# A change to a kernel

A Trainium2 kernel in Tile. Each change is traced through the code before it is run; then its result is given, and at the end why.

## The reference

~~~python
import numpy as np
def setup_inputs():
    batch, heads, seq, dim = 8, 8, 512, 64
    return {
        "q": np.random.randn(batch, heads, seq, dim).astype(np.float32),
        "k": np.random.randn(batch, heads, seq, dim).astype(np.float32),
    }
def reference(q: np.ndarray, k: np.ndarray) -> np.ndarray:
    scale = 1.0 / np.sqrt(q.shape[-1])
    return (np.einsum('bhqd,bhkd->bhqk', q, k) * scale).astype(np.float32)
import numpy as _np_drawn
_drawn = setup_inputs
def setup_inputs():
    _np_drawn.random.seed(56809997)
    return _drawn()
~~~

## The kernel

This version passes the check below.

~~~python
from contextlib import ExitStack
import concourse.bass as bass
import concourse.tile as tile
from concourse import bass_utils, mybir
from concourse._compat import with_exitstack
from concourse.masks import make_identity
@with_exitstack
def kernel_body(
    ctx: ExitStack,
    tc: tile.TileContext,
    q: bass.AP,
    k: bass.AP,
    out: bass.AP,
):
    nc = tc.nc
    B, H, S, D = q.shape
    scale = 1.0 / (D ** 0.5)
    P = 128
    UNITS = B // 2
    N = H
    M = P // (2 * H)
    R = S // M
    J = R // 2
    RO = 8
    U = S // RO
    JP = J // 2
    JJ = J // RO // 2
    W = 8
    IW = W // JJ
    TILES = N // 2
    f32 = mybir.dt.float32
    bf16 = mybir.dt.bfloat16
    q_r = q.rearrange("(v b) g (m j) d -> v (b g m) (j d)", b=2, j=R)
    k_r = k.rearrange("(v b) g (m j) d -> v (b g m) (j d)", b=2, j=R)
    out_r = out.rearrange("(v b) (t x h) (u i) k -> v (b t) (h u) x (i k)", b=2, x=2, h=2, i=RO)
    consts = ctx.enter_context(tc.tile_pool(name="consts", bufs=1))
    big_pool = ctx.enter_context(tc.tile_pool(name="big", bufs=3))
    bf_pool = ctx.enter_context(tc.tile_pool(name="bf", bufs=6))
    t_pool = ctx.enter_context(tc.tile_pool(name="t", bufs=2))
    tpsum_pool = ctx.enter_context(tc.tile_pool(name="tpsum", bufs=2, space=bass.MemoryType.PSUM))
    psum_pool = ctx.enter_context(tc.tile_pool(name="psum", bufs=2, space=bass.MemoryType.PSUM))
    pinned = tc.keep_in_program_order
    n_evac = 0
    n_tp = 0
    def evacuate(dst, src):
        nonlocal n_evac
        if n_evac % 2 == 0:
            pinned(nc.scalar.mul(out=dst, in_=src, mul=scale))
        else:
            pinned(nc.vector.tensor_scalar(out=dst, in0=src, scalar1=scale, scalar2=None,
                                           op0=mybir.AluOpType.mult))
        n_evac += 1
    def half(h):
        return slice(h * D, (h + 1) * D)
    def words(ap):
        return ap.bitcast(f32)
    def load_and_cast(v):
        xf = big_pool.tile([P, 2, 2, J * D], f32, name="big")
        both = []
        for x, src in enumerate((k_r, q_r)):
            nc.sync.dma_start(out=xf[:, x], in_=src[v].rearrange("p (s c) -> p s c", s=2))
        for x in range(2):
            xb = bf_pool.tile([P, JP, 2, D, 2], bf16, name="xb")
            wide = (1, RO)[x]
            for s in range(2):
                pinned(nc.gpsimd.tensor_copy(
                    out=xb[:, :, s].rearrange("p (g i) d e -> p g e i d", i=wide),
                    in_=xf[:, x, s].rearrange("p (g e i d) -> p g e i d", e=2, i=wide, d=D)))
            both.append(words(xb.rearrange("p j s d e -> p j (s d e)")))
        return both
    def rearrange(tp, pattern, dst):
        nonlocal n_tp
        copy = (nc.vector.tensor_copy, nc.scalar.copy)[n_tp % 2]
        n_tp += 1
        for s in range(2):
            src = tp[half(s)].rearrange(pattern, n=N, h=2)
            for h in range(2):
                pinned(copy(out=dst(s, h), in_=src[:, h]))
                yield
    def transpose(v, kb, qb):
        kT = t_pool.tile([P, N, M, 2, J], bf16, name="kT")
        qz = qzs[v % 2]
        ts[v] = (kT, qz)
        kw = words(kT)
        qw = words(qz)
        for j0 in range(0, JP, W):
            tp = tpsum_pool.tile([P, W, P], f32, name="tp")
            for j in range(W):
                pinned(nc.tensor.transpose(out=tp[:, j, :], identity=identity, in_=kb[:, j0 + j]))
            yield
            yield from rearrange(tp, "d j (n h m) -> d h n m j",
                                 lambda s, h: kw[half(h), :, :, s, j0:j0 + W])
        for i0 in range(0, RO, IW):
            tp = tpsum_pool.tile([P, IW, JJ, P], f32, name="tp")
            for i in range(IW):
                for jj in range(JJ):
                    pinned(nc.tensor.transpose(out=tp[:, i, jj, :], identity=identity,
                                               in_=qb[:, RO * jj + i0 + i]))
            yield
            yield from rearrange(tp, "d i jj (n h m) -> d h i n m jj",
                                 lambda s, h: qw[half(h), i0:i0 + IW, :, h * U // 2:(h + 1) * U // 2]
                                 .rearrange("d i n (m s jj) -> d s i n m jj", s=2, jj=JJ)[:, s])
    def scores(v, t):
        kT, qz = ts[v]
        o = big_pool.tile([P, 2, RO, S], f32, name="big")
        for x in range(2):
            n = 2 * t + x
            for i in range(0, RO, 2):
                ps = psum_pool.tile([P, 2, S], f32, name="ps")
                for w in range(2):
                    pinned(nc.tensor.matmul(out=ps[:, w, :], lhsT=qz[:, i + w, n, :],
                                            rhs=kT[:, n].rearrange("d m s j -> d (m s j)"),
                                            start=True, stop=True))
                evacuate(o[:, x, i:i + 2, :], ps)
                yield
        nc.sync.dma_start(out=out_r[v, t], in_=o.rearrange("p x i k -> p x (i k)"))
    def take(steps, count):
        for _ in range(count):
            next(steps, None)
    identity = consts.tile([P, P], dtype=f32)
    make_identity(nc, identity)
    qzs = [consts.tile([P, RO, N, P], bf16, name=f"qz{n}") for n in range(2)]
    for qz in qzs:
        nc.vector.memset(qz, 0.0)
    cast = [load_and_cast(v) for v in range(UNITS)]
    ts = {}
    for _ in transpose(0, *cast[0]):
        pass
    for v in range(UNITS):
        ahead = transpose(v + 1, *cast[v + 1]) if v + 1 < UNITS else iter(())
        for t in range(TILES):
            for n, _ in enumerate(scores(v, t)):
                take(ahead, 1 if v == 0 else int(n in (0, 2, 3, 5, 6)))
        for _ in ahead:
            pass
_INS = ['q', 'k']
_OUTS = [((8, 8, 512, 512), 'float32')]
def kernel(**inputs):
    import numpy as _np
    import concourse.bacc as _bacc
    import concourse.tile as _tile
    from concourse import mybir as _mybir
    from concourse.bass_utils import run_bass_kernel_spmd as _run
    nc = _bacc.Bacc("TRN2", target_bir_lowering=False, num_devices=1)
    arrays, args = {}, []
    for name in _INS:
        a = _np.ascontiguousarray(inputs[name])
        if a.dtype.kind in "iu":
            a = a.astype(_np.int64)
        arrays[f"in_{name}_dram"] = a
        args.append(nc.dram_tensor(f"in_{name}_dram", a.shape, _mybir.dt.from_np(a.dtype), kind="ExternalInput").ap())
    for i, (shape, dtype) in enumerate(_OUTS):
        dt = _mybir.dt.from_np(_np.dtype(dtype))
        args.append(nc.dram_tensor(f"out_{i}_dram", shape, dt, kind="ExternalOutput").ap())
    with _tile.TileContext(nc) as tc:
        kernel_body(tc, *args)
    r = _run(nc, [arrays], core_ids=[0])
    got = tuple(r.results[0][f"out_{i}_dram"] for i in range(len(_OUTS)))
    return got[0]
~~~

## The check

Each version is built for the chip and then run in the instruction-level simulator with its race detector on. The run must end, and the outputs must be finite and agree with the reference within bounds. A version can fail by a data race, a semaphore race, a deadlock, NaN or inf, wrong values, a read of memory that it has not written, or a refusal by the build. The simulator fills memory that was never written with NaN and refuses most reads of bytes that still belong to an earlier tile. Tile gives a tile its slot at its first write; tiles of one tag take their slots in the order in which the code first writes them, while other ready work may be reordered; a deadlock over slots is found when the kernel is built.

## Change 1, to the kernel above

~~~diff
--- before.py
+++ after.py
@@ -1,12 +1,7 @@
-from contextlib import ExitStack
 import concourse.bass as bass
 import concourse.tile as tile
 from concourse import bass_utils, mybir
-from concourse._compat import with_exitstack
-from concourse.masks import make_identity
-@with_exitstack
 def kernel_body(
-    ctx: ExitStack,
     tc: tile.TileContext,
     q: bass.AP,
     k: bass.AP,
@@ -28,111 +23,183 @@
     W = 8
     IW = W // JJ
     TILES = N // 2
+    CHUNKS = 4
+    SLOTS = 12
+    PAIRS = RO
     f32 = mybir.dt.float32
     bf16 = mybir.dt.bfloat16
+    mult = mybir.AluOpType.mult
+    names = ["ready", "room", "moved", "zeroed", "ident", "turn", "pe_act", "pe_dve",
+             "free0", "free1", "free2", "out_act", "out_dve", "staged"]
+    sem = {name: nc.alloc_semaphore(name) for name in names}
+    load_sems = [nc.alloc_semaphore(f"load{n}") for n in range(2 * UNITS)]
+    store_sems = [nc.alloc_semaphore(f"store{n}") for n in range(3)]
+    tc.close()
+    tc.compile()
     q_r = q.rearrange("(v b) g (m j) d -> v (b g m) (j d)", b=2, j=R)
     k_r = k.rearrange("(v b) g (m j) d -> v (b g m) (j d)", b=2, j=R)
-    out_r = out.rearrange("(v b) (t x h) (u i) k -> v (b t) (h u) x (i k)", b=2, x=2, h=2, i=RO)
-    consts = ctx.enter_context(tc.tile_pool(name="consts", bufs=1))
-    big_pool = ctx.enter_context(tc.tile_pool(name="big", bufs=3))
-    bf_pool = ctx.enter_context(tc.tile_pool(name="bf", bufs=6))
-    t_pool = ctx.enter_context(tc.tile_pool(name="t", bufs=2))
-    tpsum_pool = ctx.enter_context(tc.tile_pool(name="tpsum", bufs=2, space=bass.MemoryType.PSUM))
-    psum_pool = ctx.enter_context(tc.tile_pool(name="psum", bufs=2, space=bass.MemoryType.PSUM))
-    pinned = tc.keep_in_program_order
-    n_evac = 0
-    n_tp = 0
-    def evacuate(dst, src):
-        nonlocal n_evac
-        if n_evac % 2 == 0:
-            pinned(nc.scalar.mul(out=dst, in_=src, mul=scale))
-        else:
-            pinned(nc.vector.tensor_scalar(out=dst, in0=src, scalar1=scale, scalar2=None,
-                                           op0=mybir.AluOpType.mult))
-        n_evac += 1
+    out_r = out.rearrange("(v b) (t x h) (u i) k -> (v b t) (h u) x (i k)", b=2, x=2, h=2, i=RO)
+    bigs = [nc.alloc_sbuf_tensor(f"big{n}", [P, 2, RO, S], f32)[:] for n in range(3)]
+    xb = nc.alloc_sbuf_tensor("xb", [P, SLOTS * W, 2, D, 2], bf16)[:]
+    xs = nc.alloc_sbuf_tensor("xs", [P, W, 2, D, 2], bf16)[:]
+    kT = nc.alloc_sbuf_tensor("kT", [P, 2 * N, M, 2, J], bf16)[:]
+    qz = nc.alloc_sbuf_tensor("qz", [P, 2 * N, RO, P], bf16)[:]
+    identity = nc.alloc_sbuf_tensor("identity", [P, P], f32)[:]
+    tp = nc.alloc_psum_tensor("tp", [P, W, P], f32)[:]
+    pss = [nc.alloc_psum_tensor(f"ps{n}", [P, 2, S], f32)[:] for n in range(3)]
+    def words(ap):
+        return ap.bitcast(f32)
     def half(h):
         return slice(h * D, (h + 1) * D)
-    def words(ap):
-        return ap.bitcast(f32)
-    def load_and_cast(v):
-        xf = big_pool.tile([P, 2, 2, J * D], f32, name="big")
-        both = []
+    kw = words(kT)
+    qw = words(qz)
+    xw = words(xb.rearrange("p w s d e -> p w (s d e)"))
+    xsw = words(xs.rearrange("p w s d e -> p w (s d e)"))
+    keys = kT.rearrange("p n m s j -> p n (m s j)")
+    def xf(v):
+        return bigs[v % 3].rearrange("p x i k -> p (x i k)").rearrange(
+            "p (x s c) -> p x s c", x=2, s=2)
+    for v in range(UNITS):
+        if v == 3:
+            nc.sync.wait_ge(sem["staged"], 1)
         for x, src in enumerate((k_r, q_r)):
-            nc.sync.dma_start(out=xf[:, x], in_=src[v].rearrange("p (s c) -> p s c", s=2))
+            nc.sync.dma_start(out=xf(v)[:, x], in_=src[v].rearrange("p (s c) -> p s c", s=2)
+                              ).then_inc(load_sems[2 * v + x], 16)
+    def store_buffer(g):
+        return bigs[(g + 1) % 3]
+    for g in range(4 * UNITS):
+        nc.sync.wait_ge(sem["out_act"], g + 1)
+        nc.sync.wait_ge(sem["out_dve"], g + 1)
+        nc.sync.dma_start(out=out_r[g], in_=store_buffer(g).rearrange("p x i k -> p x (i k)")
+                          ).then_inc(store_sems[g % 3], 16)
+        if g >= 2 and g + 1 < 4 * UNITS:
+            nc.sync.wait_ge(store_sems[(g - 2) % 3], 16 * ((g - 2) // 3 + 1))
+            nc.sync.sem_inc(sem["room"], 1)
+    for n in range(3):
+        nc.sync.wait_ge(store_sems[n], 16 * len(range(n, 4 * UNITS, 3)))
+    nc.gpsimd.memset(identity, 0.0).then_inc(sem["ident"], 1)
+    nc.gpsimd.wait_ge(sem["ident"], 1)
+    nc.gpsimd.affine_select(out=identity, in_=identity, compare_op=mybir.AluOpType.not_equal,
+                            fill=1.0, base=0, pattern=[[-1, P]], channel_multiplier=1
+                            ).then_inc(sem["ident"], 1)
+    def fill(c):
+        if c > CHUNKS:
+            nc.gpsimd.wait_ge(sem["turn"], c)
+        w0 = c % SLOTS * W
+        nc.gpsimd.tensor_copy(out=xs.rearrange("p w s d e -> p (w s d e)"),
+                              in_=xb[:, w0:w0 + W].rearrange("p w s d e -> p (w s d e)")
+                              ).then_inc(sem["ready"], 1)
+    for v in range(UNITS):
         for x in range(2):
-            xb = bf_pool.tile([P, JP, 2, D, 2], bf16, name="xb")
-            wide = (1, RO)[x]
+            w0 = (v * CHUNKS + 2 * x) % SLOTS * W
+            nc.gpsimd.wait_ge(load_sems[2 * v + x], 16)
+            if v == 3:
+                nc.gpsimd.wait_ge(sem["turn"], CHUNKS)
             for s in range(2):
-                pinned(nc.gpsimd.tensor_copy(
-                    out=xb[:, :, s].rearrange("p (g i) d e -> p g e i d", i=wide),
-                    in_=xf[:, x, s].rearrange("p (g e i d) -> p g e i d", e=2, i=wide, d=D)))
-            both.append(words(xb.rearrange("p j s d e -> p j (s d e)")))
-        return both
-    def rearrange(tp, pattern, dst):
-        nonlocal n_tp
-        copy = (nc.vector.tensor_copy, nc.scalar.copy)[n_tp % 2]
-        n_tp += 1
-        for s in range(2):
-            src = tp[half(s)].rearrange(pattern, n=N, h=2)
-            for h in range(2):
-                pinned(copy(out=dst(s, h), in_=src[:, h]))
-                yield
-    def transpose(v, kb, qb):
-        kT = t_pool.tile([P, N, M, 2, J], bf16, name="kT")
-        qz = qzs[v % 2]
-        ts[v] = (kT, qz)
-        kw = words(kT)
-        qw = words(qz)
-        for j0 in range(0, JP, W):
-            tp = tpsum_pool.tile([P, W, P], f32, name="tp")
-            for j in range(W):
-                pinned(nc.tensor.transpose(out=tp[:, j, :], identity=identity, in_=kb[:, j0 + j]))
-            yield
-            yield from rearrange(tp, "d j (n h m) -> d h n m j",
-                                 lambda s, h: kw[half(h), :, :, s, j0:j0 + W])
-        for i0 in range(0, RO, IW):
-            tp = tpsum_pool.tile([P, IW, JJ, P], f32, name="tp")
-            for i in range(IW):
-                for jj in range(JJ):
-                    pinned(nc.tensor.transpose(out=tp[:, i, jj, :], identity=identity,
-                                               in_=qb[:, RO * jj + i0 + i]))
-            yield
-            yield from rearrange(tp, "d i jj (n h m) -> d h i n m jj",
-                                 lambda s, h: qw[half(h), i0:i0 + IW, :, h * U // 2:(h + 1) * U // 2]
-                                 .rearrange("d i n (m s jj) -> d s i n m jj", s=2, jj=JJ)[:, s])
-    def scores(v, t):
-        kT, qz = ts[v]
-        o = big_pool.tile([P, 2, RO, S], f32, name="big")
-        for x in range(2):
-            n = 2 * t + x
-            for i in range(0, RO, 2):
-                ps = psum_pool.tile([P, 2, S], f32, name="ps")
-                for w in range(2):
-                    pinned(nc.tensor.matmul(out=ps[:, w, :], lhsT=qz[:, i + w, n, :],
-                                            rhs=kT[:, n].rearrange("d m s j -> d (m s j)"),
-                                            start=True, stop=True))
-                evacuate(o[:, x, i:i + 2, :], ps)
-                yield
-        nc.sync.dma_start(out=out_r[v, t], in_=o.rearrange("p x i k -> p x (i k)"))
-    def take(steps, count):
-        for _ in range(count):
-            next(steps, None)
-    identity = consts.tile([P, P], dtype=f32)
-    make_identity(nc, identity)
-    qzs = [consts.tile([P, RO, N, P], bf16, name=f"qz{n}") for n in range(2)]
-    for qz in qzs:
-        nc.vector.memset(qz, 0.0)
-    cast = [load_and_cast(v) for v in range(UNITS)]
-    ts = {}
-    for _ in transpose(0, *cast[0]):
-        pass
-    for v in range(UNITS):
-        ahead = transpose(v + 1, *cast[v + 1]) if v + 1 < UNITS else iter(())
-        for t in range(TILES):
-            for n, _ in enumerate(scores(v, t)):
-                take(ahead, 1 if v == 0 else int(n in (0, 2, 3, 5, 6)))
-        for _ in ahead:
-            pass
+                src = xf(v)[:, x, s]
+                dst = xb[:, w0:w0 + JP, s]
+                if x == 0:
+                    src = src.rearrange("p (j e d) -> p j e d", e=2, d=D)
+                    dst = dst.rearrange("p j d e -> p j e d")
+                else:
+                    src = src.rearrange("p (j e i d) -> p j e i d", e=2, i=RO, d=D)
+                    dst = dst.rearrange("p (i j) d e -> p j e i d", i=RO)
+                cast = nc.gpsimd.tensor_copy(out=dst, in_=src)
+                if s == 1 and v == 0:
+                    cast.then_inc(sem["ready"], 2)
+        nc.gpsimd.drain().then_inc(sem["staged" if v == 0 else "room"], 1)
+        if v in (1, 2):
+            fill(CHUNKS + v - 1)
+    for c in range(CHUNKS + 2, CHUNKS * UNITS):
+        fill(c)
+    pe = nc.tensor
+    def turn(src, dst):
+        for w in range(W):
+            ins = pe.transpose(out=dst[:, w], identity=identity, in_=src[:, w])
+        ins.then_inc(sem["turn"], 1)
+    def take(name, count=1):
+        pe.wait_ge(sem[name], count).then_inc(sem[name], -count)
+    def scores(n2, p):
+        x, i = p // 4, p % 4 * 2
+        take(f"free{p % 3}")
+        ps = pss[p % 3]
+        for w in range(2):
+            ins = pe.matmul(out=ps[:, w, :],
+                            lhsT=qz[:, bass.ds(n2 + x, 1), i + w].rearrange("p n c -> p (n c)"),
+                            rhs=keys[:, bass.ds(n2 + x, 1)].rearrange("p n c -> p (n c)"),
+                            start=True, stop=True)
+        ins.then_inc(sem["pe_dve" if p % 2 else "pe_act"], 1)
+    pe.addr_align(bass.FETCH_BLOCK_INSTRUCTIONS, max_nops=0)
+    pe.wait_ge(sem["ident"], 2)
+    first = [tp] + [ps.rearrange("p w (c k) -> p (w c) k", k=P) for ps in pss]
+    for c in range(CHUNKS):
+        take("ready")
+        turn(xw[:, c * W:(c + 1) * W], first[c])
+    pe.wait_ge(sem["moved"], 4 * CHUNKS).then_inc(sem["moved"], -3 * CHUNKS)
+    for n in range(3):
+        pe.sem_inc(sem[f"free{n}"], 1)
+    with pe.Fori(0, CHUNKS * (UNITS - 1)) as g:
+        take("moved", CHUNKS)
+        take("room")
+        n2 = g % (2 * TILES) * 2
+        for p in range(3):
+            scores(n2, p)
+        take("ready")
+        turn(xsw, tp)
+        for p in range(3, PAIRS):
+            scores(n2, p)
+    take("moved", CHUNKS)
+    with pe.Fori(CHUNKS * (UNITS - 1), CHUNKS * UNITS) as g:
+        take("room")
+        n2 = g % (2 * TILES) * 2
+        for p in range(PAIRS):
+            scores(n2, p)
+    def move(copy, c, s, tile_):
+        v, t = divmod(c, CHUNKS)
+        n0 = v % 2 * N
+        h0 = t % 2 * W
+        if t < 2:
+            src = tile_[half(s)].rearrange("d j (n h m) -> d h n m j", n=N, h=2)
+        else:
+            src = tile_[half(s)].rearrange("d (i jj) (n h m) -> d h i n m jj", jj=JJ, n=N, h=2)
+            h0 = t % 2 * IW
+        for h in range(2):
+            if t < 2:
+                dst = kw[half(h), n0:n0 + N, :, s, h0:h0 + W]
+            else:
+                dst = qw[half(h), n0:n0 + N, h0:h0 + IW, h * U // 2:(h + 1) * U // 2].rearrange(
+                    "d n i (m s jj) -> d s i n m jj", s=2, jj=JJ)[:, s]
+            copy(out=dst, in_=src[:, h]).then_inc(sem["moved"], 1)
+    def evacuator(engine, copy, scaled, parity, done, drained):
+        engine.addr_align(bass.FETCH_BLOCK_INSTRUCTIONS // 2, max_nops=0)
+        if parity:
+            for v in range(2):
+                engine.memset(qz[:, v * N:(v + 1) * N], 0.0).then_inc(sem["zeroed"], 1)
+        for c in range(CHUNKS):
+            engine.wait_ge(sem["turn"], c + 1)
+            if c == 2:
+                engine.wait_ge(sem["zeroed"], 2)
+            move(copy, c, parity, first[c])
+        count = 0
+        for g in range(CHUNKS * UNITS):
+            o = store_buffer(g)
+            for p in range(parity, PAIRS, 2):
+                x, i = p // 4, p % 4 * 2
+                count += 1
+                engine.wait_ge(done, count)
+                scaled(o[:, x, i:i + 2, :], pss[p % 3]).then_inc(sem[f"free{p % 3}"], 1)
+                c = g + CHUNKS
+                if p in (1, 2) and c < CHUNKS * UNITS:
+                    engine.wait_ge(sem["turn"], c + 1)
+                    move(copy, c, parity, tp)
+            engine.drain().then_inc(drained, 1)
+    evacuator(nc.scalar, nc.scalar.copy,
+              lambda o, ps: nc.scalar.mul(out=o, in_=ps, mul=scale),
+              0, sem["pe_act"], sem["out_act"])
+    evacuator(nc.vector, nc.vector.tensor_copy,
+              lambda o, ps: nc.vector.tensor_scalar(out=o, in0=ps, scalar1=scale, scalar2=None,
+                                                    op0=mult),
+              1, sem["pe_dve"], sem["out_dve"])
 _INS = ['q', 'k']
 _OUTS = [((8, 8, 512, 512), 'float32')]
 def kernel(**inputs):
~~~

### Trace

1. Diff in order.
 - The imports and ExitStack go.
 - Tile scheduling ends with `tc.close()` and `tc.compile()`, and semaphores are allocated.
 - Pools become fixed tensors: `bigs` x3, `xb`, `xs`, `kT`, `qz`, `identity`, and `tp` and `pss` x3 in PSUM.
 - `out_r` merges v, b and t.
 - SP gets loads, stores and `room` grants.
 - GpSimd gets the identity, the casts and `fill`.
 - PE gets four first transposes and two `Fori` loops.
 - ACT and DVE get `evacuator`.

2. Constants: UNITS=4, N=8, M=8, J=32, JP=16, JJ=2, IW=4, CHUNKS=4, PAIRS=8. SBUF per partition: 3*32768 + 49152 + 4096 + 16384 + 32768 + 512 = 201216 B, 196.5 KiB against about 208 usable. PSUM: `tp` takes 2 banks and `pss` takes 6, which makes exactly 8. Everything fits.

3. Does the new q layout keep its order? The cast now writes index i*2+j through `"p (i j) d e -> p j e i d"`. Chunk 2 reads entries 0..7, so i=0..3 with jj=0..1. The old code placed `RO * jj + i0 + i` at `tp[:, i, jj]`, and the new source splits `(i jj)`, so the contents agree. k keeps its j order. `qw` is now n-major, and both the destination slice and `qz[:, ds(n2+x,1), i+w]` follow that. The destination has four free dimensions, as the passing copy's source already has, and the Trainium skill's SBUF page gives a 4-D operand layout.

4. Are the `xb` slots safe? Unit 0 uses entries 0..31, unit 1 32..63, unit 2 64..95, and unit 3 0..31 again. PE reads 0..31 in the first four transposes. The unit 3 cast waits `turn` >= 4, which those raise. `fill(12)` gives 12%12=0, the new unit 3 data, after that unit's drain. Units 1 and 2 are drained before `fill` reads them.

5. `xs`: `fill(4)` is its first write. `fill(5)` waits `turn` >= 5, meaning chunk 4 has been transposed; `fill(15)` waits 15. PE consumes one `ready` per chunk. The first casts give 2+2 for four chunks, then one per fill: 16 given, 4+12 taken. The increment rides on the s=1 cast only. Could s=0 still be running? Each core does its share in order and completion needs all cores, so s=1 complete implies s=0 complete.

6. Big buffers. Store g uses `bigs[(g+1)%3]`. g=0 takes buffer 1 after the unit 1 cast's `room`, g=1 takes buffer 2 after unit 2, and g=2 takes buffer 0 after unit 3. The unit 3 load overwrites buffer 0 only after `staged`. SP grants room for g+1 after store g-2: at g=2 it waits store 0 at 16 and frees buffer 1 for g=3. At g=14 it waits store 12 for g=15. Grants 3+13=16, takes 12+4=16. Can an SP grant stand in for a GpSimd one? SP's first grant needs `out_*` >= 3, which needs g=2 evacuated, so all three GpSimd grants are already consumed.

7. Store semaphores: stores g-2 and g+1 share one, but at the wait g+1 is not yet issued. No increments overlap.

8. `moved`: each chunk gives 2 from ACT (s=0) and 2 from DVE (s=1). The first four give 16; PE waits 16 and subtracts 12, leaving 4 for g=0. g=0 turns chunk 4, which g=1 takes, and so on; g=11 turns chunk 15, taken before the second loop. Could 4 be reached with one engine behind? Each can add only 2 until the next `turn`, which PE issues after the take. So `tp` is never overwritten early.

9. Reuse of `kT`/`qz` halves: chunk 8 is moved in g=4 into half 0, whose last matmuls are in g=3. The move waits `turn` 9, issued behind them; the TensorE page states matmuls complete in program order. g=4 takes chunk 7 before reading n2=8. In the second loop g=12..15 gives n2=8..14, unit 3's half.

10. PSUM sharing: ACT and DVE both read `tp` concurrently. Is that a collision? ACT reads partitions 0..63, DVE 64..127, hence different quadrants; the PSUM page says different quadrants of one bank run clean. Their SBUF writes differ in the s position of `kw` and `qw`, so no bytes meet. First chunks use four disjoint bank pairs.

11. `free`: ps0 serves p=0, 3, 6 and then 0 again; every matmul pair takes one, and every evacuation gives one. PE's initial increments come after all 16 moves, so the transposed data in `ps` is already gone. `pe_act` and `pe_dve` only grow, each by four per g, matching `count`.

12. Deadlock? In g=0 PE does p=0..2 before `ready` and `turn`. ACT evacuates 0 and 2, then moves; DVE evacuates 1, then moves. p=3 needs free0, from ACT's p=0, with no dependence on a later turn. GpSimd blocks in `fill(5)` only after granting the second room; `turn` 5 needs one room and `fill(4)`, both earlier. Unit 3's cast then grants g=2. At the tail, c=16 is excluded by `c < CHUNKS * UNITS`, and PE has no turn there. The chain has no cycle.

13. Unwritten bytes: both `qz` halves are zeroed by DVE; ACT and DVE wait `zeroed` 2 before c=2, the first q move. `identity` is gated by `ident` 2 on PE, with GpSimd's own wait between memset and select. Output drains precede `out_act` and `out_dve`, and `(v b t)` equals 4v plus the old t.

14. Remaining exposure: `take` decrements `ready` and `room` while a producer may add. Each has a single live producer at a time and counts commute, so no wait is met by a wrong increment. The builder calls `tc.close()` and `addr_align(..., max_nops=0)` cannot be judged from the printed lines. The riskiest access is the evacuation write into a `big` buffer, closed by `take("room")` before `scores`. The forecast is a pass, with doubt left in the decrementing semaphores and the raw builder calls.

Verdict before the run: it passes the check (chance of passing: 77 in 100).

### Result

The version passed the check. It also gave the right result on a Trainium2 chip.

## Why change 1 passed

A near version failed with a semaphore race:

~~~text
SemaphoreRace: DVE (I-780) increments semaphore 102:moved from 0 to 1 and is not ordered after PE (I-265)'s wait for it >= 12, which can be met by Activation (I-574) (incremented it to 3), Activation (I-575) (incremented it to 4), Activation (I-577) (incremented it to 7), Activation (I-578) (incremented it to 8), Activation (I-581) (incremented it to 9), Activation (I-582) (incremented it to 11) and also by Activation (I-574) (incremented it to 3), Activation (I-575) (incremented it to 4), Activation (I-577) (incremented it to 7), Activation (I-578) (incremented it to 8), Activation (I-581) (incremented it to 9) and this update: on hardware the wait may pass after either.
~~~

From that version to this one:

~~~diff
--- before.py
+++ after.py
@@ -136,5 +136,5 @@
         take("ready")
         turn(xw[:, c * W:(c + 1) * W], first[c])
-    take("moved", 3 * CHUNKS)
+    pe.wait_ge(sem["moved"], 4 * CHUNKS).then_inc(sem["moved"], -3 * CHUNKS)
     for n in range(3):
         pe.sem_inc(sem[f"free{n}"], 1)
~~~

The place most easily broken is the hand-over after the four first transposes. Each chunk's `move` calls add 2 to `moved` from ACT and 2 from DVE, so four chunks give 16. PE must leave 4 for the `take("moved", CHUNKS)` of g=0.

This version does it with `pe.wait_ge(sem["moved"], 4 * CHUNKS).then_inc(sem["moved"], -3 * CHUNKS)`. The value 16 needs all eight increments of each engine, so only one set of increments can meet the wait.

The near version's `take("moved", 3 * CHUNKS)` waited for 12. That can be eight from ACT and four from DVE, or other mixes. The message says so: the wait for 12 may be met with or without an Activation update, and the DVE increment from 0 to 1 is not ordered after it. That rule comes from the message.

Counted through, the near version's g=0 still needs four more increments, 16 in all, before any matmul writes `pss`. Its early `free` increments therefore likely harm no data; its behaviour on a chip was not run.

Later takes of 4 are exact: ACT and DVE add 2 each per chunk, and the next `turn` comes only after the take.

The trace in hindsight. Step 8 decided it: it counts 16 increments, a wait for 16 and a subtraction of 12, then shows that a take of 4 cannot be met with one engine behind. It does not say that a wait for 12 would be ambiguous. Recounted: 201216 B of SBUF, 8 PSUM banks, 16 `ready`, and 3+13 `room` grants against 16 takes. Step 14 left `tc.close()` and `addr_align` open because their code is not printed, and doubted the decrementing semaphores. The passed check and the right chip result settle that these calls build and run here, and the checker accepts the decrements.

To carry over. When two engines increment one semaphore and a third waits on it and subtracts, check that each increment the threshold does not count is ordered after the wait or after the increments that the wait counted; one ordered after neither, with which a second set of increments can meet the wait, is a semaphore race even if a later take completes the count.
